# A change to a kernel

A Trainium2 kernel in raw Bass. Each change is traced through the code before it is run; then its result is given, and at the end why.

## The inputs

From the reference program:

~~~python
D_MODEL = 1024
BATCH = 1
SEQ = 1024
DEPTH = 1
DEC_BATCH = 8
DEC_SEQ = 1
PAST_LEN = 8192
PAGE_SIZE = 128
D_MIX = D_MODEL
D_CONV = D_MIX // 2
D_RET = D_MIX - D_CONV
RET_HEADS = 4
RET_HD = D_RET // RET_HEADS
CONV_WIDTH = 31
CONV_BUF = CONV_WIDTH - 1
RET_CHUNK = 128
ROPE_BASE = 10000.0
N_EXPERTS = 64
TOP_K = 6
N_GROUPS = 8
TOPK_GROUPS = 4
D_EXPERT = D_MODEL // 4
D_SHARED = D_EXPERT
ROUTED_SCALE = 2.5
MOE_BLOCK = 128
EPS = 1e-6
D_IN = 2 * D_CONV + 4 * D_RET
kernel_name = 'hybrid_conv_retention_moe_step'
F32 = jnp.float32
_drawn_inputs = setup_inputs
def setup_inputs(seed: int = 0) -> dict:
    key = jax.random.key(seed)
    ks = jax.random.split(key, 32)
    nrm = jax.random.normal
    D = D_MODEL
    return {
        'x_prompt': nrm(ks[0], (BATCH, SEQ, D), F32),
        'x_sample': nrm(ks[1], (DEC_BATCH, DEC_SEQ, D), F32),
        'c_prompt': nrm(ks[2], (BATCH, D), F32),
        'c_sample': nrm(ks[3], (DEC_BATCH, D), F32),
        'state_conv': 0.5 * nrm(ks[4], (DEPTH, DEC_BATCH, CONV_BUF, D_CONV), F32),
        'state_ret': 4.0 * nrm(ks[5], (DEPTH, DEC_BATCH, RET_HEADS, RET_HD, RET_HD), F32),
        'w_ada': 0.5 * D ** -0.5 * nrm(ks[6], (DEPTH, D, 6 * D), F32),
        'b_ada': 0.02 * nrm(ks[7], (DEPTH, 6 * D), F32),
        'g_mix': 1.0 + 0.02 * nrm(ks[8], (DEPTH, D), F32),
        'g_ffn': 1.0 + 0.02 * nrm(ks[9], (DEPTH, D), F32),
        'w_in': D ** -0.5 * nrm(ks[10], (DEPTH, D, D_IN), F32),
        'conv_w': CONV_WIDTH ** -0.5 * nrm(ks[11], (DEPTH, CONV_WIDTH, D_CONV), F32),
        'conv_b': 0.02 * nrm(ks[12], (DEPTH, D_CONV), F32),
        'conv_norm_g': 1.0 + 0.02 * nrm(ks[13], (DEPTH, D_CONV), F32),
        'conv_norm_b': 0.02 * nrm(ks[14], (DEPTH, D_CONV), F32),
        'ret_norm_g': 1.0 + 0.02 * nrm(ks[15], (DEPTH, D_RET), F32),
        'ret_norm_b': 0.02 * nrm(ks[16], (DEPTH, D_RET), F32),
        'w_out': D_MIX ** -0.5 * nrm(ks[17], (DEPTH, D_MIX, D), F32),
        'w_router': D ** -0.5 * nrm(ks[18], (DEPTH, D, N_EXPERTS), F32),
        'router_bias': 0.01 * nrm(ks[19], (DEPTH, N_EXPERTS), F32),
        'w1': D ** -0.5 * nrm(ks[20], (DEPTH, N_EXPERTS, D, D_EXPERT), F32),
        'w3': D ** -0.5 * nrm(ks[21], (DEPTH, N_EXPERTS, D, D_EXPERT), F32),
        'w2': D_EXPERT ** -0.5 * nrm(ks[22], (DEPTH, N_EXPERTS, D_EXPERT, D), F32),
        'ws1': D ** -0.5 * nrm(ks[23], (DEPTH, D, D_SHARED), F32),
        'ws3': D ** -0.5 * nrm(ks[24], (DEPTH, D, D_SHARED), F32),
        'ws2': D_SHARED ** -0.5 * nrm(ks[25], (DEPTH, D_SHARED, D), F32),
        'g_final': 1.0 + 0.02 * nrm(ks[26], (D,), F32),
    }
def setup_inputs(seed=0):
    import zlib
    import numpy as np
    out = dict(_drawn_inputs(seed))
    spreads = {}
    factors = {'g_mix': 2.864,
     'conv_norm_g': 4.073,
     'conv_norm_b': 6.124,
     'ret_norm_b': 5.031,
     'g_final': 7.669,
     'conv_b': 3.279,
     'ret_norm_g': 2.783}
    for name, (base, spread) in spreads.items():
        noise = np.random.default_rng([zlib.crc32(name.encode()), seed]).standard_normal(out[name].shape)
        drawn = base * np.exp(spread * noise) if base else spread * noise
        out[name] = __import__('jax').numpy.asarray(drawn.astype(out[name].dtype))
    for name, factor in factors.items():
        out[name] = (out[name] * factor).astype(out[name].dtype)
    return out
~~~

## The kernel

This version passes the check below. Parts that the changes do not touch are left out, as marked.

~~~python
import math
import numpy as np
import concourse.bass as bass
import concourse.mybir as mybir
from concourse.alu_op_type import AluOpType as ALU
from contextlib import ExitStack
P = 128
D = 1024
KT = D // P
SEQ, NS = 1024, 8
TP = SEQ // P
NT = TP + 1
ROWS = NT * P
DC, DR, H, HD = 512, 512, 4, 128
CT = DC // P
CW = 31
PAST = 8192
NE, NG, PER, TOPG, TOPK = 64, 8, 8, 4, 6
DE = 256
# ... lines 20 to 22 left out
TOKENS = SEQ + NS
RANKS = (10, 8, 7, 7, 6, 6, 6, 6, 6, 5, 5, 5, 5, 5, 5, 5) + (4,) * 10 + (3,) * 19 + (2,) * 12 + (1,) * 7
# ... lines 25 to 50 left out
LINE = tuple(x for group in GROUPS for x in group)
QUARTERS = ()
for group in GROUPS:
    own = [(LINE.index(x), q) for x in group for q in range(RANKS[x])]
# ... lines 55 to 74 left out
ROUNDS = -(-(TOKENS - min(CAPS)) // P)
# ... lines 76 to 82 left out
class Steps:
    def __init__(self, eng, sem):
        self.eng, self.sem, self.base, self.k = eng, sem, 0, 0
    def add(self, ins):
        ins.then_inc(self.sem, 1)
        self.k += 1
    def link(self, ins):
        self.add(ins)
        self.eng.wait_ge(self.sem, self.base + self.k)
    def at(self, base):
        self.base, self.k = base, 0
def build(nc, t, out):
    with ExitStack() as ctx:
        def sb(name, shape, dt=F32):
            return ctx.enter_context(nc.sbuf_tensor(name, shape, dt))
        def sem(name):
            return ctx.enter_context(nc.semaphore(name))
        c_in, bada_in, csilu, c_posed, cT_ready, ada_done, mod_ready, mod_stored, consts_in = (
            sem(n) for n in "c_in bada_in csilu c_posed cT_ready ada_done mod_ready mod_stored consts_in".split())
        wout_in, modv_in, smod1_in, smod2_in, smod3_in, state_zero, x_in, rope_in, xr_in, norm1_ssq, norm1_std = (
            sem(n) for n in "wout_in modv_in smod1_in smod2_in smod3_in state_zero x_in rope_in xr_in norm1_ssq norm1_std".split())
        h_scaled, h_ready, x_posed, hT_ready, ub_done, ua_done, uq_done, uk_done, uv_done, ug_done, sig_ready = (
# ... lines 105 to 112 stand in the diff
            sem(n) for n in "catB_ready wout_done y_gated x2_ready norm2_ssq norm2_std x2_stored h2_ready h2_stored h2_posed".split())
        h2T_ready, router_done, score_ready, topk_done, cvec_in, cvec_posed, cvec_ready, glu_last_out = (
            sem(n) for n in "h2T_ready router_done score_ready topk_done cvec_in cvec_posed cvec_ready glu_last_out".split())
        newconv_out, newret_out, s0_in, sconv_in, cs_posed, cs_half, s_cross_done, crossT_ready, cross_posed = (
            sem(n) for n in "newconv_out newret_out s0_in sconv_in cs_posed cs_half s_cross_done crossT_ready cross_posed".split())
        sret_ready, vmask_ready, state_mm, state_upd, disp_in, pos_done, table_filled, spare_in = (
            sem(n) for n in "sret_ready vmask_ready state_mm state_upd disp_in pos_done table_filled spare_in".split())
        dest_ready, slots_out, slot_in, slot_posed, slot_ready, rank_ready, rank_posed, line_ready, shw_in = (
            sem(n) for n in "dest_ready slots_out slot_in slot_posed slot_ready rank_ready rank_posed line_ready shw_in".split())
        xgT_ready, rounds_posed, h_done, silu_ready, hid_ready, hid_posed, hidT_ready, y_done, y_evac = (
            sem(n) for n in "xgT_ready rounds_posed h_done silu_ready hid_ready hid_posed hidT_ready y_done y_evac".split())
        x3_ready, fin_ssq, fin_std, dve_step, pool_step = (
            sem(n) for n in "x3_ready fin_ssq fin_std dve_step pool_step".split())
        pool_free, sp_free, ab_posed, ab_ready, x2_in, sample_in, x3s_ready, sample_ready = (
            sem(n) for n in "pool_free sp_free ab_posed ab_ready x2_in sample_in x3s_ready sample_ready".split())
        ada_in = [sem(f"ada_in{r}") for r in range(4)]
        win_in = [sem(f"win_in{g}") for g in range(6)]
        ring_in = [sem(f"ring_in{r}") for r in range(RING + 1)]
        acc_in = win_in[0:TP // 2]
        rows_summed = win_in[TP // 2]
        sum_done, gated = sem("sum_done"), sem("gated")
        fin_ready, fin_stored = sem("fin_ready"), sem("fin_stored")
        more_in, more_ready, rounds_known = sem("more_in"), sem("more_ready"), sem("rounds_known")
        gathered, scattered = ([sem(f"{n}{r}") for r in range(2)] for n in ("gathered", "scattered"))
# ... lines 137 to 166 left out
        ident = sb("ident", [P, P])
# ... lines 168 to 182 left out
        mods = sb("mods", [P, 5, D])
        A_m, B_m, gt_m, A_f, B_f = (mods[:, v, :] for v in range(5))
# ... lines 185 to 187 left out
        ada_part = [gret[:, s // 2, 256 * (s % 2):256 * (s % 2) + 256] for s in range(4)]
        cvec = sb("cvec", [P, 12])
        cw = sb("cw", [P, CT, CW])
        x_t = sb("x_t", [P, D])
        hT = sb("hT", [P, KT, P])
# ... lines 193 to 198 left out
        k_r = sb("k_r", [P, DR])
# ... lines 200 to 204 left out
        kT = sb("kT", [P, H, P])
# ... lines 206 to 226 left out
        ssq1, std1, rstd1, ssq2, std2, rstd2 = (st[:, i:i + 1] for i in range(6))
# ... lines 228 to 234 left out
        pick, wfull = tk[:, 384:448], tk[:, 448:512]
# ... lines 236 to 238 left out
        U = [ctx.enter_context(nc.psum_tensor(f"U{i}", [P, 512], F32)) for i in range(2)]
        X = ctx.enter_context(nc.psum_tensor("X", [P, D], F32))
        T0 = ctx.enter_context(nc.psum_tensor("T0", [P, 512], F32))
# ... lines 242 to 244 left out
        T4 = T0[:, :].rearrange("p (h n) -> p h n", h=4)
# ... lines 246 to 263 left out
        slot_i = kT[:, 0, 0:64].bitcast(I32)
        slot_w = kT[:, 1, 0:64]
        slot_base = k_d[:, 192:192 + NU]
        tok_qb = q_r[:, 0:256].bitcast(I32).rearrange("p (q b) -> p q b", q=4)
        e_row, quarter_no, steps = dcol[:, 0:1], dcol[:, 1:3], dcol[:, 3:3 + ROUNDS]
# ... lines 269 to 274 stand in the diff
        same_row = maskT[:, 0, :]
        VECTOR = (1, 0, 2, 3, 4, 5)
        ORDER = (GB, GA, GV, GQ, GG, GK)
        ADA_AT = {(0, GQ): (8,), (0, GG): (9, 10), (0, GK): (11, 12, 13, 14), (1, GB): (15, 16, 17, 18), (1, GA): (19, 20, 21, 22, 23)}
        BANK = {GB: 0, GA: 1, GV: 0, GQ: 1, GG: 0, GK: 1}
        def floor(n):
            return max(n, 0) if isinstance(n, int) else n
        def scores_of(m):
            if isinstance(m, int):
# ... lines 284 to 293 left out
        def _(sp):
            def load_ada(p):
                v, k, r = VECTOR[p // 4], p % 4, p % 4
                if p >= 4:
                    sp.wait_ge(ada_done, p - 3)
                sp.dma_start(ada_w[r], t["w_ada"][0][256 * k:256 * k + 256, D * v:D * v + D].rearrange(
                    "(k p) n -> p k n", p=P)).then_inc(ada_in[r], 16)
            def store_mod(x):
                sp.wait_ge(mod_ready, x + 1)
                for j in range(4):
                    at = D * VECTOR[x] + 256 * j
                    sp.dma_start(mod_rows[:, at:at + 256], ada_part[x % 4][32 * j:32 * j + 9, :]).then_inc(mod_stored, 16)
            sp.dma_start(xr[0:1, :], t["c_prompt"]).then_inc(c_in, 16)
            sp.dma_start(xr[1:9, :], t["c_sample"]).then_inc(c_in, 16)
            sp.dma_start(ident[:, :], t["ident"]).then_inc(c_in, 16)
            for p in range(4):
                load_ada(p)
            for j in range(4):
                cols = slice(256 * j, 256 * j + 256)
                rows = t["b_ada"].rearrange("a (v n) -> a v n", v=6)[0:1, :, cols]
                sp.dma_start(ada_bias[32 * j:32 * j + 32], rows.to_broadcast([32, 6, 256])).then_inc(bada_in, 16)
# ... lines 315 to 320 stand in the diff
                sp.dma_start(cvrow[4 * n:4 * n + 4, :], t[name][0].rearrange("(c p) -> c p", p=P)).then_inc(cvec_in, 16)
            sp.dma_start(cv[0:CW, :, :], t["conv_w"][0].rearrange("w (c p) -> w c p", p=P)).then_inc(cvec_in, 16)
            for x, g in enumerate(ORDER):
# ... lines 324 to 328 left out
                         (toks, "toks"), (dcol, "dcol"), (blk_no, "blk_no"), (quart, "quart"),
                         (shared_f, "shared_at")):
                sp.dma_start(o[:], t[n]).then_inc(consts_in, 16)
# ... lines 332 to 342 stand in the diff
            def store_route(m):
                sp.wait_ge(x2_ready, m + 1)
                sp.dma_start(x2_rows[bass.ds(m * P, P), :], xr[:, :]).then_inc(x2_stored, 16)
                sp.wait_ge(h2_ready, m + 1)
                sp.dma_start(h2_rows[bass.ds(m * P, P), :], xr[:, :]).then_inc(h2_stored, 16)
            def load_residual(j):
                if isinstance(j, int) and j == 0:
# ... lines 350 to 353 left out
                if isinstance(j, int) and j == TP:
                    sp.dma_start(xr[0:NS, :], t["x_sample"][:, 0, :]).then_inc(xr_in, 16)
                else:
                    sp.dma_start(xr[:, :], t["x_prompt"][0][bass.ds(j * P, P), :]).then_inc(xr_in, 16)
# ... lines 358 to 364 stand in the diff
            load_rope(0)
            for p in range(19, 23):
                load_ada(p)
            store_mod(3)
            load_ada(23)
# ... lines 370 to 372 left out
            for v, m in ((2, 2), (3, 4), (4, 3)):
                sp.dma_start(mods[:, v, :], everywhere(mod_rows[0:1, D * m:D * m + D])).then_inc(modv_in, 16)
            sp.dma_start(gret[:, 0, :], everywhere(t["ret_norm_g"][0:1, :])).then_inc(modv_in, 16)
# ... lines 376 to 381 stand in the diff
                for x in range(2):
                    sp.dma_start(acc_rows[bass.ds(i * 2 * P + TABLE * x - 4 * P, 2 * P), :], t["zeros"]).then_inc(spare_in, 16)
# ... lines 384 to 391 stand in the diff
            store_route(TP - 3)
            load_residual(TP - 2)
# ... lines 394 to 411 left out
            def load_down(e, r):
                sp.dma_start(ring[r][:, KT * 2 * DE:],
                             t["w2"][0][bass.ds(e, 1)].rearrange("a (p f) n -> p (a f n)", p=P)).then_inc(ring_in[r], 16)
# ... lines 415 to 418 left out
            sp.wait_ge(uk_done, NT)
# ... lines 420 to 422 left out
            sp.wait_ge(x_posed, NT)
            sp.dma_start(gt_f, everywhere(mod_rows[0:1, 5 * D:6 * D])).then_inc(x2_in, 16)
            sp.wait_ge(glu_ready, NT)
            sp.dma_start(out["new_conv_sample"][0][:, CW - 2, :], glu[0:NS, :]).then_inc(newconv_out, 16)
            sp.wait_ge(S_ready, TP)
            sp.dma_start(out["new_ret_prompt"][0, 0].rearrange("h d e -> d h e"), S[:, :, :]).then_inc(newret_out, 16)
            sp.wait_ge(y_gated, TP)
            sp.dma_start(mods[0:NS, 2, :], mod_rows[1:9, 2 * D:3 * D]).then_inc(smod2_in, 16)
            store_route(TP - 1)
            sp.dma_start(mods[0:NS, 3, :],
                         mod_rows[1:9, 4 * D:5 * D]).then_inc(smod3_in, 16)
            sp.dma_start(mods[0:NS, 4, :], mod_rows[1:9, 3 * D:4 * D]).then_inc(smod3_in, 16)
# ... lines 435 to 481 left out
            sp.dma_start(x2_s, in_pieces(x2_rows[SEQ:TOKENS, :])).then_inc(sample_in, 16)
            for b in range(NS):
                rows = slice(b * P // NS, (b + 1) * P // NS)
                sp.dma_start(gt_s[rows], in_pieces(mod_rows[1 + b:2 + b, 5 * D:6 * D])).then_inc(sample_in, 16)
# ... lines 486 to 489 left out
            sp.dma_start(acc_s, in_pieces(acc_rows[SEQ:TOKENS, :])).then_inc(sample_in, 16)
            sp.dma_start(odd_s, in_pieces(acc_rows[TABLE + SEQ:TABLE + TOKENS, :])).then_inc(sample_in, 16)
# ... lines 492 to 503 left out
        def _(pe):
            mm, tr = nc.tensor.matmul, nc.tensor.transpose
            pe.wait_ge(csilu, 1)
            for k in range(KT):
                last = tr(X[:, 16 * k:16 * k + 9], xr[0:9, P * k:P * k + P], ident[0:9, 0:9])
            last.then_inc(c_posed, 1)
            pe.wait_ge(cT_ready, 1)
            def ada_pair(p):
# ... lines 512 to 514 left out
                    pe.wait_ge(mod_ready, x - 1)
                for k in range(2):
                    for j in range(4):
# ... lines 518 to 535 stand in the diff
            tr(T0[:, P:P + 12], cvrow[0:12, :], ident[0:12, 0:12]).then_inc(cvec_posed, 1)
            def x_trans(i):
                pe.wait_ge(h_ready, i + 1)
                pe.wait_ge(h2T_ready, floor(i - 2))
# ... lines 540 to 545 stand in the diff
                    pe.wait_ge(win_in[ORDER.index(g)], 16)
                for k in range(KT):
                    last = mm(U[BANK[g]][:, :], hT[:, k, :], w_in[:, k, 512 * g:512 * g + 512], start=k == 0, stop=k == KT - 1)
                last.then_inc(done, 1)
                if isinstance(i, int):
                    for p in ADA_AT.get((i, g), ()):
                        ada_pair(p)
            def four(src, done, free, n, ready, m, bank=T4):
                pe.wait_ge(ready, m)
                pe.wait_ge(free, n)
                for c in range(4):
                    last = tr(bank[:, c, :], src[:, P * c:P * c + P], ident[:, :])
                last.then_inc(done, 1)
# ... lines 559 to 563 left out
            def state_product(n):
                h, half = n // 2, n % 2
                pe.wait_ge(state_upd, floor(n - 1))
# ... lines 567 to 574 left out
            def router(m, n):
                pe.wait_ge(h2T_ready, m + 1)
                pe.wait_ge(S_ready, n)
# ... lines 578 to 580 left out
            def positions(m, chosen, n):
                pe.wait_ge(topk_done, m + 1)
                pe.wait_ge(catB_ready, n)
                pe.wait_ge(dest_ready, m)
                mm(pos_m, tri[:, :], chosen, start=True, stop=True)
                mm(cnt_m, mean_w[:, :], chosen, start=True, stop=True).then_inc(pos_done, 1)
            def mix_out(m):
                pe.wait_ge(catA_part, 4 * (m + 1))
                pe.wait_ge(catB_ready, m + 1)
                for n in range(2):
                    for k in range(KT):
                        last = mm(R[:, 512 * n:512 * n + 512], cat[:, k, :], w_out[:, k, 512 * n:512 * n + 512],
                                  start=k == 0, stop=k == KT - 1)
                last.then_inc(wout_done, 1)
            def body(i, front=True, tail=True, route=True, nxt=True, place=True):
                j, m = i - 1, i - 2
# ... lines 597 to 611 stand in the diff
                    pe.wait_ge(kT_ready, j + 1)
                    for h in range(H):
                        last = mm(T4[:, h, :], kT[:, h, :], qT[:, h, :], start=True, stop=True)
                    last.then_inc(scores_done, 1)
                if front:
                    project(i, GV, uv_done, sig_ready, i + 1)
                if tail and prompt:
                    pe.wait_ge(sm_ready, j + 1)
                    if isinstance(i, int) and i == 1:
# ... lines 621 to 624 left out
                    pe.wait_ge(S_ready, j)
# ... lines 626 to 631 left out
                    pe.wait_ge(kd_ready, j + 1)
# ... lines 633 to 635 left out
                    last.then_inc(ret_done, 1)
                if tail and not prompt:
                    pe.wait_ge(dest_ready, i - 3)
                    pe.wait_ge(kT_ready, j + 1)
                    pe.wait_ge(s0_in, 16 * NS)
                    pe.wait_ge(k_rot, NT)
# ... lines 642 to 651 left out
                    pe.wait_ge(kT_ready, NT)
# ... lines 653 to 665 left out
                if tail:
                    pe.wait_ge(sm_ready, min(j + 1, TP) if isinstance(j, int) else j + 1)
# ... lines 668 to 670 left out
                if tail:
                    pe.wait_ge(cen_ready, j + 1)
                    norm_sum(sq, sum2_done, sq_ready, j + 1)
                if route:
                    router(m, min(i, TP) if isinstance(i, int) else i)
                if front:
                    project(i, GK, uk_done, q_rot, i + 1)
                if tail and not prompt:
                    for n in range(H, 2 * H):
# ... lines 680 to 690 stand in the diff
            pe.wait_ge(state_zero, 1)
            body(1, route=False, place=False)
            pe.wait_ge(wout_in, 16)
# ... lines 694 to 701 stand in the diff
            mix_out(TP)
            positions(TP - 1, pick, NT)
            def tiles_of(parts):
                step = math.gcd(*(width for _, width, _ in parts))
                for at, width, weights in parts:
                    for x in range(at, at + width, step):
                        yield slice(32 * x, 32 * x + 32 * step), weights
            def up(n, parts, z):
                pe.wait_ge(xgT_ready, n + 1)
                for k in range(KT):
# ... lines 712 to 720 left out
            def down(n, parts):
                pe.wait_ge(hidT_ready, n + 1)
                pe.wait_ge(y_evac, n)
                for half in range(2):
                    for f in range(FT):
                        at = KT * 2 * DE + D * f + 512 * half
# ... lines 727 to 730 left out
            def rank_products():
# ... lines 732 to 734 left out
                mm(U[0][0:1, 64:128], blk_no[0:NE, 0:1], in_line[0:NE, :], start=True, stop=True).then_inc(rank_posed, 1)
# ... lines 736 to 749 left out
            pe.wait_ge(h2T_ready, TP)
# ... lines 751 to 777 left out
            for x in range(2, NX):
# ... lines 779 to 784 left out
                if x == 3:
                    pe.wait_ge(rounds_posed, 1)
                    mm(U[0][0:1, 0:NE], rounds_c[0:NE, :], ident[0:NE, 0:NE], start=True, stop=True).then_inc(rounds_posed, 1)
# ... lines 788 to 800 left out
            for i in range(TP):
                pe.wait_ge(acc_in[i // 2], 16 + 64)
                pe.wait_ge(gated, floor(i - 1))
# ... lines 804 to 807 left out
                if i == 1:
                    pe.wait_ge(fin_ssq, 1)
                    mm(T0[:, 0:1], same_row, ssq_f[TP], start=True, stop=True).then_inc(rows_summed, 1)
        @block.scalar
        def _(act):
# ... lines 813 to 817 left out
            nc.scalar.activation(cT[:, :, 0:9], X[:, 0:16 * KT].rearrange("p (k n) -> p k n", k=KT)[:, :, 0:9],
                                 ACT.Copy).then_inc(cT_ready, 1)
            act.wait_ge(cT_ready, 1)
            def norm1(i):
                act.wait_ge(x_in, 16 * (i + 1))
                act.wait_ge(glu_ready, i)
                nc.scalar.activation(junk, x_t[:, :], ACT.Square, accum_out=ssq1).then_inc(norm1_ssq, 1)
                act.wait_ge(norm1_ssq, i + 1)
                act.wait_ge(h_scaled, i)
                nc.scalar.activation(std1, ssq1, ACT.Sqrt, scale=1.0 / D, bias=eps_c[:, 0:1]).then_inc(norm1_std, 1)
                act.wait_ge(norm1_std, i + 1)
            def hT_copy(i):
# ... lines 830 to 835 stand in the diff
                nc.scalar.activation(junk2, xr[:, :], ACT.Square, accum_out=ssq2).then_inc(norm2_ssq, 1)
                act.wait_ge(norm2_ssq, m + 1)
                nc.scalar.activation(std2, ssq2, ACT.Sqrt, scale=1.0 / D, bias=eps_c[:, 0:1]).then_inc(norm2_std, 1)
                act.wait_ge(norm2_std, m + 1)
            def h2T_copy(m):
                act.wait_ge(h2_posed, m + 1)
                nc.scalar.activation(h2T[:, :, :], Xk, ACT.Copy).then_inc(h2T_ready, 1)
                act.wait_ge(h2T_ready, m + 1)
            def score(m):
                act.wait_ge(router_done, m + 1)
                act.wait_ge(topk_done, floor(m - 1))
                nc.scalar.activation(scores_of(m), R2[:, 0:NE], ACT.Sigmoid).then_inc(score_ready, 1)
                act.wait_ge(score_ready, m + 1)
            def body(i, front=True, tail=True, route=True, nxt=True):
                j, m = i - 1, i - 2
                if tail:
# ... lines 852 to 865 stand in the diff
                    act.wait_ge(uv_done, i + 1)
                    act.wait_ge(ret_done, i)
                    nc.scalar.activation(v_t[:, :], U[0][:, :], ACT.Copy).then_inc(v_ready, 1)
                    act.wait_ge(v_ready, i + 1)
                if nxt:
                    norm1(i + 1)
                prompt = not (isinstance(j, int) and j == TP)
                if tail and not prompt:
                    act.wait_ge(s_cross_done, 1)
                    nc.scalar.activation(crossT, U[0][:, 0:H * NS].rearrange("p (h b) -> p h b", h=H),
                                         ACT.Copy).then_inc(crossT_ready, 1)
                    act.wait_ge(crossT_ready, 1)
                    for c in range(CT):
                        act.wait_ge(cs_posed, c + 1)
                        for r in range(2):
                            nc.scalar.activation(cbuf[:, c, 4 * r:4 * r + 4, 0:CW - 1],
                              T0[:, 128 * r:128 * r + 120].rearrange("p (b w) -> p b w", b=4), ACT.Copy).then_inc(
                                  cs_half, 1)
                            act.wait_ge(cs_half, 2 * c + r + 1)
                if tail:
                    act.wait_ge(gn_var, j + 1)
                    nc.scalar.activation(gstd[:, :], mv[:, :, 1], ACT.Sqrt, bias=eps_c[:, 0:1]).then_inc(gn_std, 1)
# ... lines 888 to 890 left out
                if tail:
                    act.wait_ge(cen_ready, j + 1)
                    nc.scalar.activation(sq, cv[:, :, :], ACT.Square).then_inc(sq_ready, 1)
                    act.wait_ge(sq_ready, j + 1)
                if tail:
                    act.wait_ge(sum2_done, j + 1)
                    nc.scalar.activation(T0[:, P:2 * P], T0[:, 0:P], ACT.Sqrt, bias=eps_c[:, 0:1]).then_inc(std_c, 1)
# ... lines 898 to 900 left out
                if front:
                    act.wait_ge(ug_done, i + 1)
                    act.wait_ge(ret_ready, i)
                    nc.scalar.activation(sg[:, :], U[0][:, :], ACT.Silu).then_inc(sg_ready, 1)
                    act.wait_ge(sg_ready, i + 1)
                if tail:
                    act.wait_ge(cnorm_ready, j + 1)
                    act.wait_ge(router_done, m + 1)
                    for c in range(CT):
                        nc.scalar.activation(cat[:, c, :], cv[:, c, :], ACT.Silu, scale=cvec[:, CT + c:CT + c + 1],
                                             bias=cvec[:, 2 * CT + c:2 * CT + c + 1]).then_inc(catA_part, 1)
                        act.wait_ge(catA_part, 4 * j + c + 1)
                if tail:
# ... lines 914 to 939 stand in the diff
                act.wait_ge(h_done, n + 1)
                act.wait_ge(hid_ready, n)
                nc.scalar.activation(hsil, U[1][:, 0:DE], ACT.Silu).then_inc(silu_ready, 1)
# ... lines 943 to 958 left out
            def last_norm(i, ssq):
                nc.scalar.activation(std_f[i], ssq, ACT.Sqrt, scale=1.0 / D, bias=eps_c[:, 0:1]).then_inc(fin_std, 1)
# ... lines 961 to 970 left out
        def _(dve):
            v = nc.vector
            own = Steps(dve, dve_step)
            link = own.link
# ... lines 975 to 978 left out
            link(v.memset(cT, 0.0))
            v.memset(S[:, :, :], 0.0).then_inc(state_zero, 1)
# ... lines 981 to 991 stand in the diff
                    dve.wait_ge(mod_stored, 64 * 4)
                o = ada_part[x % 4]
# ... lines 994 to 996 left out
                    ins = v.scalar_tensor_tensor(o, o, 1.0, ada_gain[:, VECTOR[x] // 4, :], ALU.add, ALU.mult)
                ins.then_inc(mod_ready, 1)
# ... lines 999 to 1006 stand in the diff
            v.tensor_copy(cvec[:, :], T0[:, P:P + 12]).then_inc(cvec_ready, 1)
            dve.wait_ge(cvec_ready, 1)
            def rotate(o, bank, done, i):
                u = U[bank][:, :].rearrange("p (g d) -> p g d", d=HD // 2)
                uh = U[bank][:, :].rearrange("p (h z d) -> p h z d", h=H, z=2)
                th = rt2[:, :].rearrange("p (h z d) -> p h z d", h=H, z=2)
                half = [P, H, HD // 2]
                v.tensor_tensor(o[:, :].rearrange("p (g d) -> p g d", d=HD // 2), u,
                                rope[:, 0, :].unsqueeze(1).to_broadcast([P, 2 * H, HD // 2]), ALU.mult)
# ... lines 1016 to 1019 left out
            def conv(first, last):
                ins = None
                for w in range(first, last):
                    for c in range(CT):
                        if w == 0:
                            ins = v.tensor_scalar(cv[:, c, :], win[:, c, 0:P], cw[:, c, 0:1], cvec[:, c:c + 1], ALU.mult, ALU.add)
                        else:
                            dve.wait_ge(dve_step, own.base + conv_step[c])
# ... lines 1028 to 1091 left out
            def place(m, chosen, n):
# ... lines 1093 to 1107 left out
            def state_update(n):
                h, half = n // 2, n % 2
                dve.wait_ge(state_mm, n + 1)
                new = U[n % 2][:, :].rearrange("p (k c e) -> p k c e", k=2, c=2)
                for k in range(2):
                    sl = S0[:, 2 * half + k, :, h, :]
                    ins = v.scalar_tensor_tensor(sl, sl, float(GAMMA[h]), new[:, k], ALU.mult, ALU.add)
                ins.then_inc(state_upd, 1)
                dve.wait_ge(state_upd, n + 1)
            def body(i, front=True, tail=True, route=True, nxt=True, lag=True, late=True):
# ... lines 1118 to 1123 stand in the diff
                    conv(0, TAPS[0])
                if late:
                    place(m - 2, pick, i - 1)
                if route:
                    residual(m)
                if isinstance(i, int) and i == 1:
                    ada_vector(3)
                if tail and prompt:
# ... lines 1132 to 1136 left out
                if front:
# ... lines 1138 to 1141 left out
                    v.tensor_tensor(glu[:, :], U[1][:, :], sig[:, :], ALU.mult).then_inc(glu_ready, 1)
# ... lines 1143 to 1145 left out
                if tail and prompt:
                    v.tensor_tensor(k_d[:, :].rearrange("p (h d) -> p h d", h=H), k_r[:, :].rearrange("p (h d) -> p h d", h=H),
                                    bc(k_dec, h3), ALU.mult).then_inc(kd_ready, 1)
                    dve.wait_ge(kd_ready, j + 1)
                    if isinstance(i, int) and i == 1:
                        ada_vector(5)
                    dve.wait_ge(scores_done, j + 1)
                    v.tensor_tensor(sm[:, :, :], T4, maskT[:, :, :], ALU.mult).then_inc(sm_ready, 1)
                    dve.wait_ge(sm_ready, j + 1)
                    conv(TAPS[2], TAPS[3])
                    dve.wait_ge(ret_done, j + 1)
# ... lines 1157 to 1161 left out
                    ins.then_inc(S_ready, 1)
                    dve.wait_ge(S_ready, j + 1)
# ... lines 1164 to 1252 left out
            before = own.base + own.k
# ... lines 1254 to 1336 left out
            v.tensor_reduce(rounds_c[0:NE, :], over[0:NE, :], AX.X, ALU.add).then_inc(rounds_posed, 1)
# ... lines 1338 to 1378 left out
            link(v.reciprocal(rstd_f[TP], std_f[TP]))
            v.scalar_tensor_tensor(acc_s, acc_s, rstd_f[TP], g_s, ALU.mult, ALU.mult).then_inc(sample_ready, 1)
        @block.gpsimd
        def _(pool):
            g_ = nc.gpsimd
# ... lines 1384 to 1390 stand in the diff
                own.link(g_.tensor_tensor(o, o, gret[:, 0, :], ALU.mult))
                own.link(g_.tensor_tensor(o, o, gret[:, 1, :], ALU.add))
                pool.wait_ge(sg_ready, j + 1)
                g_.tensor_tensor(o, o, sg[:, :], ALU.mult).then_inc(ret_ready, 1)
            def fill_list(m, rows=P):
                pool.wait_ge(dest_ready, m + 1)
                pool.sem_inc(pool_free, 1)
                for k in range(TOPK):
# ... lines 1399 to 1421 stand in the diff
            def gather(x):
                u, n = EXEC[x]
                pool.wait_ge(xgT_ready, floor(x - 1))
                if x == 0:
                    pool.wait_ge(x_posed, NT)
                if x == 1:
                    pool.wait_ge(wout_done, NT)
                if u is None:
                    pool.wait_ge(h2_stored, 16 * (n + 1))
                    at = shared_i[:, 0:4 * NT].rearrange("p (q b) -> p q b", q=4)[:, :, n:n + 1]
                else:
                    at = tok_qb[:, :, u:u + 1]
# ... lines 1434 to 1438 left out
            def scatter(x):
                u, n = EXEC[x]
                at = shared_i[:, 4 * NT + n:4 * NT + n + 1] if u is None else slot_i[:, u:u + 1]
# ... lines 1442 to 1474 left out
            with pool.Fori(0, ROUNDS) as rd:
                with pool.If(rd < rounds):
                    with pool.Fori(0, NE) as s:
# ... lines 1478 to 1480 left out
                        for q in range(4):
                            pool.indirect_dma_start(xgs[0][:, QW * q:QW * q + QW], None, h2_quarters,
                                                    bass.IndirectOffsetOnAxis(ap=tok_cur[:, 0, q:q + 1], axis=0),
# ... lines 1484 to 1486 left out
                        pool.indirect_dma_start(acc_rows, bass.IndirectOffsetOnAxis(ap=slot_cur, axis=0), y_sbs[0], None,
                                                bounds_check=2 * TABLE - 1, oob_is_err=True,
# ... lines 1489 to 1495 stand in the diff
    pos = np.concatenate([np.arange(SEQ), np.full(NS, PAST), np.zeros(ROWS - TOKENS)]).astype(f)
    inv = (10000.0 ** (-np.arange(HD // 2) / (HD // 2))).astype(f)
    ang = pos[:, None] * inv[None, :]
    cos, sin = np.cos(ang.astype(np.float64)), np.sin(ang.astype(np.float64))
    i = np.arange(P, dtype=np.float64)
    gam = np.array(GAMMA)
    rel = i[None, :] - i[:, None]
    mask = np.where(rel[:, None, :] >= 0, gam[None, :, None] ** np.maximum(rel, 0)[:, None, :], 0.0) * HD ** -0.5
    rows = np.concatenate([gam[None, :] ** (i[:, None] + 1) * HD ** -0.5, gam[None, :] ** (P - 1 - i[:, None]),
                           np.tile(gam[None, :] * HD ** -0.5, (P, 1))], 1)
# ... lines 1506 to 1508 left out
    def every(row):
        return np.tile(np.asarray(row, dtype=np.float64)[None, :], (P, 1))
# ... lines 1511 to 1514 left out
    return {
        "ident": np.eye(P), "mean_w": np.full((P, P), 1.0 / DC), "tri": np.triu(np.ones((P, P)), 1), "maskT": mask,
        "rows_c": rows, "lt": np.tile((g[None, :] < g[:, None])[None], (P, 1, 1)),
        "same_row": np.kron(np.eye(NS), np.ones((P // NS, P // NS))),
        "rope": np.stack([cos, -sin, sin], 1), "blk_no": i[:, None], "quart": (i // 32)[:, None] / 4,
        "list_base": base, "list_pad": np.tile(np.stack([TOKENS + entry % P, 0.0 * entry], 1), (NE, 1)), "toks": token,
        "dcol": np.concatenate([LCAP // 32 * i[:, None], np.resize([q for _, q in QUARTERS], 2 * P).reshape(2, P).T,
                                np.tile(P * np.arange(ROUNDS)[None, :], (P, 1))], 1),
# ... lines 1523 to 1525 left out
        "disp": np.concatenate([every(NE - 1.0 - e), every(np.resize([LINE[x] for x, _ in QUARTERS], 2 * P)), every(LINE), every(CAPS), base], 1),
    }
OUTS = {
    "y_prompt": (1, SEQ, D), "y_sample": (NS, 1, D), "new_conv_prompt": (1, 1, CW - 1, DC), "new_ret_prompt": (1, 1, H, HD, HD),
    "new_conv_sample": (1, NS, CW - 1, DC), "new_ret_sample": (1, NS, H, HD, HD),
}
def kernel(**inputs):
    import concourse.bacc as bacc
    from concourse.bass_utils import run_bass_kernel_spmd
# ... lines 1535 to 1540 stand in the diff
    r = run_bass_kernel_spmd(nc, [{"in_" + name: a for name, a in arrays.items()}], core_ids=[0])
    return tuple(r.results[0]["out_" + name] for name in OUTS)
~~~

## The check

Each version is built for the chip and then run in the instruction-level simulator with its race detector on. The run must end, and the outputs must be finite and agree with the reference within bounds. A version can fail by a data race, a semaphore race, a deadlock, NaN or inf, wrong values, a read of memory that it has not written, or a refusal by the build. The simulator fills memory that was never written with NaN and refuses most reads of bytes that still belong to an earlier tile.

## Change 1, to the kernel above

~~~diff
--- before.py
+++ after.py
@@ -105,8 +105,8 @@
             sem(n) for n in "h_scaled h_ready x_posed hT_ready ub_done ua_done uq_done uk_done uv_done ug_done sig_ready".split())
         glu_ready, q_rot, k_rot, v_ready, sg_ready, glu_posed, win_ready, q_posed, qT_ready, k_posed, kT_ready = (
             sem(n) for n in "glu_ready q_rot k_rot v_ready sg_ready glu_posed win_ready q_posed qT_ready k_posed kT_ready".split())
-        scores_done, sm_ready, kd_ready, ret_done, S_ready, conv_ready, win_shifted, sum1_done, cen_ready = (
-            sem(n) for n in "scores_done sm_ready kd_ready ret_done S_ready conv_ready win_shifted sum1_done cen_ready".split())
+        scores_done, sm_ready, kd_ready, ret_done, S_ready, conv_ready, win_shifted, xT_in, sum1_done, cen_ready = (
+            sem(n) for n in "scores_done sm_ready kd_ready ret_done S_ready conv_ready win_shifted xT_in sum1_done cen_ready".split())
         sq_ready, sum2_done, std_c, cnorm_ready, catA_part, gn_var, gn_std, gn_ready, ret_ready, ret_posed = (
             sem(n) for n in "sq_ready sum2_done std_c cnorm_ready catA_part gn_var gn_std gn_ready ret_ready ret_posed".split())
         catB_ready, wout_done, y_gated, x2_ready, norm2_ssq, norm2_std, x2_stored, h2_ready, h2_stored, h2_posed = (
@@ -269,6 +269,7 @@
         list_q = list_tab.rearrange("(r j) a -> r (j a)", j=32)
         blk_no = sb("blk_no", [P, 1])
         pos_m, cnt_m = R2[:, 0:NE], R2[:, NE:2 * NE]
+        A_col, B_col = mods[:, 1, 0:KT], mods[:, 1, KT:2 * KT]
         gt_f, g_fin = mods[:, 0, :], mods[:, 1, :]
         x2_t += [mods[:, 2, :], mods[:, 3, :]]
         x2_s, gt_s, g_s = (gret[:, 0, SW * x:SW * x + SW] for x in range(3))
@@ -315,6 +316,7 @@
                 for x, name in enumerate(("g_mix", "g_ffn")):
                     sp.dma_start(ada_gain[32 * j:32 * j + 32, x, :], everywhere(t[name][0:1, cols], 32)).then_inc(bada_in, 16)
             sp.dma_start(x_t[:, :], t["x_prompt"][0, 0:P, :]).then_inc(x_in, 16)
+            sp.dma_start(hT[:, :, :], t["x_prompt_t"][0:P].rearrange("p (k n) -> p k n", k=KT)).then_inc(xT_in, 16)
             for p in range(4, 8):
                 load_ada(p)
             for n, name in enumerate(("conv_b", "conv_norm_g", "conv_norm_b")):
@@ -332,11 +334,14 @@
             sp.dma_start(w_rt[:, :, :], t["w_router"][0].rearrange("(k p) n -> p k n", p=P)).then_inc(consts_in, 16)
             sp.dma_start(bias_r[:, :], everywhere(t["router_bias"][0:1, :])).then_inc(consts_in, 16)
             def load_next(i):
-                sp.wait_ge(x_posed, i + 1)
+                sp.wait_ge(norm1_ssq, i + 1)
                 if isinstance(i, int) and i + 1 == TP:
                     sp.dma_start(x_t[0:NS, :], t["x_sample"][:, 0, :]).then_inc(x_in, 16)
                 else:
                     sp.dma_start(x_t[:, :], t["x_prompt"][0][bass.ds((i + 1) * P, P), :]).then_inc(x_in, 16)
+            def load_turned(i):
+                sp.wait_ge(uk_done, i + 1)
+                sp.dma_start(hT[:, :, :], t["x_prompt_t"][bass.ds((i + 1) * P, P)].rearrange("p (k n) -> p k n", k=KT)).then_inc(xT_in, 16)
             def load_rope(i):
                 sp.wait_ge(k_rot, i + 1)
                 sp.dma_start(rope[:, :, :], t["rope"][bass.ds((i + 1) * P, P)]).then_inc(rope_in, 16)
@@ -358,7 +363,10 @@
             store_mod(0)
             store_mod(1)
             load_next(0)
-            for p in range(8, 19):
+            for p in range(8, 15):
+                load_ada(p)
+            load_turned(0)
+            for p in range(15, 19):
                 load_ada(p)
             store_mod(2)
             load_next(1)
@@ -376,6 +384,7 @@
             sp.dma_start(gret[:, 1, :], everywhere(t["ret_norm_b"][0:1, :])).then_inc(modv_in, 16)
             sp.dma_start(w_out[:, :, :], t["w_out"][0].rearrange("(k p) n -> p k n", p=P)).then_inc(wout_in, 16)
             sp.dma_start(list_tab.rearrange("(b r) a -> b (r a)", b=NE), t["list_pad"].rearrange("(b r) a -> b (r a)", b=NE)).then_inc(table_filled, 16)
+            load_turned(1)
             load_residual(0)
             load_rope(1)
             with sp.Fori(2, TP - 1) as i:
@@ -384,8 +393,9 @@
                 load_next(i)
                 store_route(i - 2)
                 load_residual(i - 1)
+                load_turned(i)
                 load_rope(i)
-            sp.wait_ge(h_ready, TP)
+            sp.wait_ge(hT_ready, TP)
             sp.dma_start(mods[0:NS, 0, :], mod_rows[1:9, D:2 * D]).then_inc(smod1_in, 16)
             sp.dma_start(mods[0:NS, 1, :], mod_rows[1:9, 0:D]).then_inc(smod1_in, 16)
             load_next(TP - 1)
@@ -518,18 +528,17 @@
                         last = mm(R[32 * j:32 * j + 32, 512 * (x % 2):512 * (x % 2) + 256], cT[:, 2 * k2 + k, :],
                                   ada_w[r][:, k, 256 * j:256 * j + 256], start=k2 + k == 0, stop=k2 + k == 4)
                 last.then_inc(ada_done, 1)
-            def spread_row(x, outs):
+            def turn_vector(x):
                 pe.wait_ge(mod_ready, x + 1)
-                for j in range(4):
-                    last = mm(outs[j // 2][:, 256 * (j % 2):256 * (j % 2) + 256], ident[:, 32 * j:32 * j + 1].to_broadcast([P, P]),
-                              ada_part[x][:, :], start=True, stop=True)
+                for half in range(2):
+                    last = tr(U[x][:, P * half:P * half + P], ada_part[x][:, P * half:P * half + P], ident[:, :])
                 last.then_inc(ab_posed, 1)
             for p in range(6):
                 ada_pair(p)
-            spread_row(0, (X[:, 0:512], X[:, 512:1024]))
+            turn_vector(0)
             ada_pair(6)
             ada_pair(7)
-            spread_row(1, (U[0], U[1]))
+            turn_vector(1)
             pe.wait_ge(cvec_in, 64)
             for c in range(CT):
                 tr(T0[:, 32 * c:32 * c + CW], cv[0:CW, c, :], ident[0:CW, 0:CW])
@@ -540,6 +549,10 @@
                 for k in range(KT):
                     last = tr(Xk[:, k, :], x_t[:, P * k:P * k + P], ident[:, :])
                 last.then_inc(x_posed, 1)
+            def spread_std(i):
+                pe.wait_ge(h_scaled, i + 1)
+                pe.wait_ge(h2T_ready, floor(i - 2))
+                mm(X[:, 0:P], rstd1.to_broadcast([P, P]), ident[:, :], start=True, stop=True).then_inc(x_posed, 1)
             def project(i, g, done, free, n):
                 pe.wait_ge(free, n)
                 if isinstance(i, int) and i == 0:
@@ -597,15 +610,15 @@
                 prompt = not (isinstance(j, int) and j == TP)
                 if tail:
                     four(q_r, q_posed, win_ready, j + 1, q_rot, j + 1)
+                if place:
+                    positions(m - 2, pick, i - 1)
+                if tail:
+                    four(k_r, k_posed, qT_ready, j + 1, k_rot, j + 1)
+                if route:
+                    mix_out(m)
                 if front:
                     pe.wait_ge(hT_ready, i + 1)
                     project(i, GB, ub_done, sg_ready, i)
-                if place:
-                    positions(m - 2, pick, i - 1)
-                if route:
-                    mix_out(m)
-                if tail:
-                    four(k_r, k_posed, qT_ready, j + 1, k_rot, j + 1)
                 if front:
                     project(i, GA, ua_done, k_rot, i)
                 if tail and prompt:
@@ -680,11 +693,13 @@
                         state_product(n)
                 if tail:
                     four(o_t[:, :, :].rearrange("p h e -> p (h e)"), ret_posed, score_ready, j, ret_ready, j + 1, R24)
-                if nxt:
-                    x_trans(i + 1)
+                if nxt and isinstance(i, int) and i + 1 == TP:
+                    x_trans(TP)
+                elif nxt:
+                    spread_std(i + 1)
                 if front:
                     four(glu, glu_posed, cnorm_ready, i, glu_ready, i + 1)
-            x_trans(0)
+            spread_std(0)
             pe.wait_ge(cvec_ready, 1)
             body(0, tail=False, route=False, place=False)
             pe.wait_ge(consts_in, 16 * 13)
@@ -694,8 +709,9 @@
             body(2, place=False)
             body(3, place=False)
             body(4)
-            with pe.Fori(5, TP) as i:
+            with pe.Fori(5, TP - 1) as i:
                 body(i)
+            body(TP - 1)
             body(TP, nxt=False)
             body(TP + 1, front=False, nxt=False)
             positions(TP - 2, pick, NT)
@@ -830,6 +846,13 @@
                 act.wait_ge(x_posed, i + 1)
                 nc.scalar.activation(hT[:, :, :], Xk, ACT.Copy).then_inc(hT_ready, 1)
                 act.wait_ge(hT_ready, i + 1)
+            def hT_scale(i):
+                act.wait_ge(h_ready, i + 1)
+                act.wait_ge(ab_ready, 2)
+                for k in range(KT):
+                    last = nc.scalar.activation(hT[:, k, :], hT[:, k, :], ACT.Identity, scale=A_col[:, k:k + 1], bias=B_col[:, k:k + 1])
+                last.then_inc(hT_ready, 1)
+                act.wait_ge(hT_ready, i + 1)
             def norm2(m, n):
                 act.wait_ge(x2_ready, m + 1)
                 act.wait_ge(k_rot, n)
@@ -852,14 +875,16 @@
                     act.wait_ge(q_posed, j + 1)
                     nc.scalar.activation(qT[:, :, :], T4, ACT.Copy).then_inc(qT_ready, 1)
                     act.wait_ge(qT_ready, j + 1)
+                if tail:
+                    act.wait_ge(k_posed, j + 1)
+                    nc.scalar.activation(kT[:, :, :], T4, ACT.Copy).then_inc(kT_ready, 1)
+                    act.wait_ge(kT_ready, j + 1)
+                if front and not (isinstance(i, int) and i == TP):
+                    hT_scale(i)
                 if front:
                     act.wait_ge(ub_done, i + 1)
                     nc.scalar.activation(sig[:, :], U[0][:, :], ACT.Sigmoid).then_inc(sig_ready, 1)
                     act.wait_ge(sig_ready, i + 1)
-                if tail:
-                    act.wait_ge(k_posed, j + 1)
-                    nc.scalar.activation(kT[:, :, :], T4, ACT.Copy).then_inc(kT_ready, 1)
-                    act.wait_ge(kT_ready, j + 1)
                 if route:
                     norm2(m, min(i, NT) if isinstance(i, int) else i)
                 if front:
@@ -914,26 +939,26 @@
                     act.wait_ge(ret_posed, j + 1)
                     nc.scalar.activation(cat[:, CT:, :], R24, ACT.Copy).then_inc(catB_ready, 1)
                     act.wait_ge(catB_ready, j + 1)
-                if nxt:
-                    hT_copy(i + 1)
+                if nxt and isinstance(i, int) and i + 1 == TP:
+                    hT_copy(TP)
                 if front:
                     act.wait_ge(glu_posed, i + 1)
                     act.wait_ge(win_shifted, i)
                     nc.scalar.activation(win[:, :, CW - 1:], T4, ACT.Copy).then_inc(win_ready, 1)
                     act.wait_ge(win_ready, i + 1)
             norm1(0)
-            act.wait_ge(ab_posed, 1)
-            nc.scalar.activation(A_m, X[:, :], ACT.Copy).then_inc(ab_ready, 1)
-            act.wait_ge(ab_posed, 2)
-            for c in range(2):
-                nc.scalar.activation(B_m[:, 512 * c:512 * c + 512], U[c][:, :], ACT.Copy).then_inc(ab_ready, 1)
-            hT_copy(0)
+            for x, col in enumerate((A_col, B_col)):
+                act.wait_ge(ab_posed, x + 1)
+                nc.scalar.activation(col.rearrange("p (j z) -> p j z", z=2), U[x][:, 0:2 * P].rearrange("p (z j r) -> p j z r", z=2, j=4)[:, :, :, 0],
+                                     ACT.Copy).then_inc(ab_ready, 1)
+            act.wait_ge(ab_ready, 2)
             body(0, tail=False, route=False)
             body(1, route=False)
             body(2)
             body(3)
-            with act.Fori(4, TP) as i:
+            with act.Fori(4, TP - 1) as i:
                 body(i)
+            body(TP - 1)
             body(TP, nxt=False)
             body(TP + 1, front=False, nxt=False)
             def blk_silu(n):
@@ -981,11 +1006,19 @@
             dve.wait_ge(state_zero, 1)
             def norm1(i):
                 dve.wait_ge(norm1_std, i + 1)
-                link(v.reciprocal(rstd1, std1))
+                dve.wait_ge(x_posed, i)
                 if isinstance(i, int) and i == TP:
+                    link(v.reciprocal(rstd1[0:NS, :], std1[0:NS, :]))
                     dve.wait_ge(smod1_in, 32)
-                v.scalar_tensor_tensor(x_t[:, :], x_t[:, :], rstd1, A_m, ALU.mult, ALU.mult).then_inc(h_scaled, 1)
+                    v.scalar_tensor_tensor(x_t[0:NS, :], x_t[0:NS, :], rstd1[0:NS, :], A_m[0:NS, :], ALU.mult, ALU.mult).then_inc(h_scaled, 1)
+                else:
+                    v.reciprocal(rstd1, std1).then_inc(h_scaled, 1)
                 dve.wait_ge(h_scaled, i + 1)
+            def scale_turned(i):
+                dve.wait_ge(x_posed, i + 1)
+                dve.wait_ge(xT_in, 16 * (i + 1))
+                v.tensor_tensor(hT[:, :, :], hT[:, :, :], X[:, 0:P].unsqueeze(1).to_broadcast([P, KT, P]), ALU.mult).then_inc(h_ready, 1)
+                dve.wait_ge(h_ready, i + 1)
             def ada_vector(x):
                 dve.wait_ge(ada_done, 4 * x + 4)
                 if x > 3:
@@ -999,8 +1032,8 @@
                 dve.wait_ge(mod_ready, x + 1)
             dve.wait_ge(bada_in, 16 * 12)
             ada_vector(0)
-            dve.wait_ge(ab_ready, 1)
             norm1(0)
+            scale_turned(0)
             ada_vector(1)
             dve.wait_ge(cvec_posed, 1)
             link(v.tensor_copy(cw[:, :, :], T0[:, 0:P].rearrange("p (c w) -> p c w", c=CT)[:, :, 0:CW]))
@@ -1118,6 +1151,8 @@
                 j, m = i - 1, i - 2
                 prompt = not (isinstance(j, int) and j == TP)
                 h3, c3 = [P, H, HD], [P, CT, P]
+                if front and not (isinstance(i, int) and i in (0, TP)):
+                    scale_turned(i)
                 if tail and prompt:
                     dve.wait_ge(win_ready, j + 1)
                     dve.wait_ge(catA_part, 4 * j)
@@ -1384,7 +1419,7 @@
             own = Steps(pool, pool_step)
             def shift(i):
                 pool.wait_ge(h_scaled, i + 1)
-                g_.tensor_tensor(x_t[:, :], x_t[:, :], B_m, ALU.add).then_inc(h_ready, 1)
+                g_.tensor_tensor(x_t[0:NS, :], x_t[0:NS, :], B_m[0:NS, :], ALU.add).then_inc(h_ready, 1)
             def ret_out(j):
                 o = o_t[:, :, :].rearrange("p h e -> p (h e)")
                 pool.wait_ge(gn_ready, j + 1)
@@ -1399,23 +1434,20 @@
                     pool.indirect_dma_start(list_tab, bass.IndirectOffsetOnAxis(ap=list_row[0:rows, k:k + 1], axis=0),
                                             list_val[0:rows, k, :], None, bounds_check=NE * LCAP - 1,
                                             oob_is_err=False).then_inc(slots_out, 16)
-            pool.wait_ge(ab_ready, 3)
-            shift(0)
-            shift(1)
             pool.wait_ge(modv_in, 80)
-            ret_out(0)
-            shift(2)
-            for i in range(2, 4):
-                ret_out(i - 1)
-                shift(i + 1)
+            for j in range(3):
+                ret_out(j)
             pool.wait_ge(table_filled, 16)
             before = own.k
-            with pool.Fori(4, TP) as i:
+            with pool.Fori(4, TP - 1) as i:
                 own.at((i - 4) * POOL_LOOP + before)
                 fill_list(i - 4)
                 ret_out(i - 1)
-                shift(i + 1)
                 assert own.k == POOL_LOOP, own.k
+            own.at(before + (TP - 5) * POOL_LOOP)
+            fill_list(TP - 5)
+            ret_out(TP - 2)
+            shift(TP)
             own.at(before + (TP - 4) * POOL_LOOP)
             fill_list(TP - 4)
             ret_out(TP - 1)
@@ -1489,7 +1521,7 @@
                                                 compute_op=ALU.add).then_inc(scattered[0], 16)
 GAMMA = [1.0 - 2.0 ** (-5.0 - h) for h in range(H)]
 TAPS = (16, 19, 19, 28)
-DVE_LOOP = 155
+DVE_LOOP = 154
 POOL_LOOP = 2
 def constants():
     f = np.float32
@@ -1535,6 +1567,8 @@
     nc = bacc.Bacc("TRN2", target_bir_lowering=False, num_devices=1)
     arrays = {name: np.ascontiguousarray(a) for name, a in inputs.items()}
     arrays |= {name: np.ascontiguousarray(a.astype(np.float32)) for name, a in constants().items()}
+    turned = arrays["x_prompt"][0].reshape(TP, P, KT, P)
+    arrays["x_prompt_t"] = np.ascontiguousarray(turned.transpose(0, 3, 2, 1).reshape(SEQ, D))
     t = {name: nc.dram_tensor("in_" + name, a.shape, F32, kind="ExternalInput").ap() for name, a in arrays.items()}
     out = {name: nc.dram_tensor("out_" + name, shape, F32, kind="ExternalOutput").ap() for name, shape in OUTS.items()}
     build(nc, t, out)
~~~

### Trace

1. Hunks in order.
 - Names: new semaphore `xT_in`. `A_col` and `B_col` are `mods[:, 1, 0:8]` and `mods[:, 1, 8:16]`, inside `B_m`.
 - SP: an early DMA of `x_prompt_t` into `hT`; `load_next` now waits `norm1_ssq`; new `load_turned` waits `uk_done`; `smod1` loads wait `hT_ready` TP.
 - PE: `spread_row` becomes `turn_vector` (transposes into `U[0]`, `U[1]`); `x_trans` becomes `spread_std` into `X[:, 0:P]` for tiles 0 to 7; body order moves; the loop ends one trip earlier.
 - ACT: new `hT_scale`; kT copy moved up; column copies replace the A and B rows.
 - DVE: `norm1` only makes `rstd1` for prompt tiles; new `scale_turned` at the start of a body and in the prologue.
 - Pool: `shift` only for tile TP; loop shortened.
 - Constants: `DVE_LOOP` 154; `x_prompt_t` built on the host.

2. Is the host layout right? `reshape(TP, P, KT, P)` gives (tile, token, k, p); `transpose(0, 3, 2, 1)` gives (tile, p, k, token). Row `i*P + p` holds k-major runs of 128 tokens, matching `"p (k n) -> p k n"`. So `hT[p, k, n]` is x of token n, feature 128k+p, as `project` needs.

3. Are `A_col` and `B_col` right? Partition group j of `ada_part[x]` carries vector columns 256j to 256j+255, with its prompt row at partition 32j. The transpose of half z puts feature 256j+128z+p at `U[x][p, 128z+32j]`. The ACT view `"p (z j r) -> p j z r"` at r=0 stores it at column 2j+z, and k=2j+z. The index agrees. The operands are SBUF into PSUM for PE and PSUM into SBUF for ACT, which the engine table in the Trainium skill's PSUM page allows. The copy into `A_col` touches `U[0]` while PE may write `U[1]`, separate 2 KiB banks.

4. Is the spread of `rstd1` right? `mm(X[:, 0:P], rstd1.to_broadcast([P, P]), ident[:, :])` gives out[m, n] = sum over k of rstd1[k]·ident[k, n] = rstd1[n]. Every partition then has the token's factor along the free axis, and `scale_turned` multiplies `[P, KT, P]` by it with one PSUM input and one SBUF input. Then `hT_scale` applies A and B per partition. The arithmetic holds.

5. Prologue order on DVE, with semaphore values. The printed sequence after `state_zero` and `bada_in` is `ada_vector(0)`, `norm1(0)`, `scale_turned(0)`, `ada_vector(1)`.
 - `ada_vector(0)` waits `ada_done` 4 and raises `mod_ready` to 1.
 - `norm1(0)` waits `norm1_std` 1 and `x_posed` 0, and raises `h_scaled` to 1.
 - `scale_turned(0)` waits `x_posed` 1 and `xT_in` 16.
 - Only afterwards `ada_vector(1)` runs `ins.then_inc(mod_ready, 1)`, taking `mod_ready` to 2.

6. Who raises `x_posed` to 1? The printed increments sit in `spread_std` and `x_trans`, both on PE; for tile 0 the call is `spread_std(0)`, after the definition of `body`. PE program order before it is: pairs 0 to 5, `turn_vector(0)`, pairs 6 and 7, `turn_vector(1)`, the cvec transposes, then `spread_std(0)`.
 - `turn_vector(0)` waits `mod_ready` 1: met by `ada_vector(0)`.
 - Pairs 6 and 7: SP has issued their loads through `load_ada(4..7)`, each waiting `ada_done` 1 to 4, which pairs 0 to 3 supply. The omitted line of `ada_pair` that waits `mod_ready, x - 1` asks for at most 0 with x=1. These complete.
 - `turn_vector(1)` runs `pe.wait_ge(mod_ready, x + 1)`, that is 2.

7. Could `mod_ready` reach 2 another way? Its increment shown is the one in `ada_vector` on DVE, one per call, and the next call stands behind `scale_turned(0)`. DVE sits at `dve.wait_ge(x_posed, i + 1)` with value 0. PE sits at `mod_ready` 2 with value 1. Each needs the other's later instruction. Both waits are in instruction streams that run in order, so neither engine can step over its wait.

8. Could the earlier arrangement explain why the wait was harmless before? There the DVE ran `ab_ready` 1, `norm1(0)`, `ada_vector(1)`, and `norm1(0)` needed nothing after `spread_row(1)` on PE: `ab_ready` 1 came from `spread_row(0)`. The new `scale_turned(0)` pulls a need for PE's `spread_std(0)` in front of `ada_vector(1)`, and that is where the cycle arises.

9. The other engines at that point. ACT has done `norm1(0)`, passes `ab_posed` 1, copies `A_col`, then blocks at `ab_posed` 2, which is raised by `turn_vector(1)`. SP reaches `store_mod(1)`, waiting `mod_ready` 2. Pool waits `modv_in` 80, whose DMAs stand behind SP's wait. No engine breaks the cycle.

10. Remaining places, briefly.
 - `load_turned(0)` stands after `load_ada(14)`, which needs `ada_done` 11, supplied before the GK projection through pairs up to 10. It then waits `uk_done` 1, and pairs 11 to 14 already have their loads. No second cycle there.
 - `load_next(i)` after `norm1_ssq` i+1: for prompt tiles the ACT square is the printed reader of `x_t`, so the overwrite is ordered.
 - `x_posed` totals 8 spreads plus one `x_trans`, which is NT=9 as later waits ask. `hT_ready` reaches TP after `hT_scale(7)`, so the `smod1` loads follow the last read of the columns.
 - `DVE_LOOP` 155 to 154: one `link` per trip leaves `norm1`, since the prompt branch raises `h_scaled` directly.
 - Pool: `before + (TP - 5) * POOL_LOOP` continues the count after the three trips of the loop from 4 to 6.
 - Before the stall, the `hT` DMA into unused bytes meets no printed access; the reader waits `xT_in`.

11. Weighing. The layout, indices and buffer reuse trace through. The start does not: DVE waits `x_posed` 1 before `ada_vector(1)`, and PE waits `mod_ready` 2 in `turn_vector(1)` before `spread_std(0)`. This holds on every schedule and at the first tile, before any output is made, and no earlier race or refusal appears in the printed lines. The forecast is a deadlock.

Verdict before the run: it deadlocks (chance of passing: 3 in 100).

### Result

The version deadlocked.

~~~text
DeadlockException: Deadlock detected!
simulate(): machine quiescent with 20 timeline(s) still parked — deadlock:
  Core 0: DVE waits for PE, PE waits for DVE.
  The program has branches, so an instruction said to be still to come may never run.
  Core 0: DVE is stuck at I-6314 (EventSemaphore, just before kernel.py:1020): x_posed (Sem122) is 0 and must be >= 1. PE I-1748 (Matmult, kernel.py:555) would add 1, but comes 8 instructions after I-1738, where PE is stuck; 7 more instructions would add to it.
  Core 0: PE is stuck at I-1738 (Matmult, kernel.py:534): mod_ready (Sem106) i
~~~

## Trying a fix

Steps 5 to 7 found this. DVE at x_posed 0, needing 1, is `scale_turned(0)`; the PE increment at I-1748 is `spread_std(0)`. PE at mod_ready (I-1738) is `turn_vector(1)`, message cut there. A repair must let `ada_vector(1)` run before DVE takes that x_posed wait.

~~~diff
--- before.py
+++ after.py
@@ -1034,6 +1034,6 @@
             ada_vector(0)
             norm1(0)
+            ada_vector(1)
             scale_turned(0)
-            ada_vector(1)
             dve.wait_ge(cvec_posed, 1)
             link(v.tensor_copy(cw[:, :, :], T0[:, 0:P].rearrange("p (c w) -> p c w", c=CT)[:, :, 0:CW]))
~~~

`ada_vector(1)` needs `ada_done` 8, which pairs 6 and 7 raise before PE waits for `mod_ready` 2. PE then reaches `spread_std(0)` with `h_scaled` already 1 and releases `scale_turned(0)`; PE asks for `cvec_ready` only afterwards. No count changes. The remaining risk is a fault behind the stall, such as bytes of `hT` lent to a left-out prologue view, or an order in the later bodies. The printed waits there agree, so a pass is likely. Chance of passing: 82 in 100.

The patched version passed the check.

The pass confirms that the new order of the two DVE calls ends the stall and that the version's outputs agree with the reference; the patched version was not run on a chip. The patch cures the fault. Scaling of tile 0 in `hT` now starts only after `ada_vector(1)`, so starting it earlier is given up. PE's order was another place to mend: `spread_std(0)` ahead of `turn_vector(1)` needs only `h_scaled` 1, which DVE raises before either of the swapped calls. So the try's sentence that a repair must let `ada_vector(1)` run before that `x_posed` wait is too strict.

## Why change 1 failed

The deciding rule comes from the code and the message: a wait cannot be met by an instruction behind a wait that needs this one first. Before the change, DVE's first normalisation needed nothing that PE issued after its second spread. A chip would likely hang too (not run): the Trainium skill's page on debugging hangs names unsatisfiable semaphore waits as a usual cause.

The trace in hindsight. The forecast was right, and for the right cause. Steps 5 to 7 decided it, and step 8 correctly named what protected the earlier kernel.

Step 6 is false on one small point: it calls the wait on `mod_ready, x - 1` in `ada_pair` an omitted line, but that line is printed; the value the step draws from it stands.

Recounted: `load_ada(14)` needs `ada_done` 11, the Pool loop makes 3 trips, and `x_posed` ends at 9. Step 6 reads `ada_pair`, of which lines 512 to 514 are left out; the message bears out that pairs 6 and 7 complete, since it has PE stuck 8 instructions ahead of the product in `spread_std(0)`, which is in `turn_vector(1)`. The patched version's pass also agrees with the layout and index checks of steps 2 to 4 and the doubts closed in step 10.

To carry over. When a change makes one engine wait for a product of another engine, list both engines' instructions in order and check that no earlier wait on the producer needs, directly or through a third engine, an increment that the waiting engine issues only after the new wait.
